# A change to a kernel

A Trainium2 kernel in raw Bass. Each change is traced through the code before it is run; then its result is given, and at the end why.

## The inputs

From the reference program:

~~~python
D_MODEL = 1024
BATCH = 1
SEQ = 256
DEPTH = 2
MLA_HEADS = 8
MLA_NOPE = 64
MLA_ROPE = 32
MLA_QK = MLA_NOPE + MLA_ROPE
MLA_V = 64
MLA_Q_RANK = 384
MLA_KV_RANK = 256
ROPE_BASE = 10000.0
Q_BLOCK = 128
GLA_HEADS = 4
GLA_DK = 64
GLA_DV = 128
GLA_GATE_RANK = 16
GLA_TAU = 16.0
GLA_CHUNK = 64
S5_CH = 512
S5_GROUP = 16
S5_GROUPS = S5_CH // S5_GROUP
S5_STATE = 64
S5_DT_MIN = 0.001
S5_DT_MAX = 0.1
N_BRANCH = 3
BRANCH_W = 512
D_FF = 4 * D_MODEL
EPS = 1e-6
IN_SIZES = (MLA_Q_RANK, MLA_KV_RANK, MLA_ROPE,
            GLA_HEADS * GLA_DK, GLA_HEADS * GLA_DK, GLA_HEADS * GLA_DV, GLA_GATE_RANK, GLA_HEADS * GLA_DV,
            S5_CH,
            N_BRANCH * D_MODEL)
D_IN = sum(IN_SIZES)
DEPTH_2 = 1
HEAD_DIM = 64
HEADS_PER_GROUP = 8
DILATED_GROUPS = ((128, 1), (512, 4), (2048, 16))
N_GROUPS = len(DILATED_GROUPS)
N_ATTN_HEADS = N_GROUPS * HEADS_PER_GROUP
ATTN_W = N_ATTN_HEADS * HEAD_DIM
ATTN_OUT_W = HEADS_PER_GROUP * HEAD_DIM
BLOCK = 128
RMS_EPS = 1e-6
def setup_inputs(seed=0):
    out = dict(first_inputs(seed))
    for name, value in second_inputs(seed + 1).items():
        if name != "x":
            out[name + "_2"] = value
    return out
def setup_inputs(seed=0):
    import zlib
    import numpy as np
    out = dict(_drawn_inputs(seed))
    spreads = {}
    factors = {'mla_q_norm_g': 8.0,
     'mla_kv_norm_g': 8.0,
     'mla_q_head_g': 8.0,
     'mla_k_head_g': 8.0,
     'gla_b_gate': 2.752,
     'gla_out_g': 5.876,
     's5_lam_re': 64.0,
     's5_b_re': 3.423,
     's5_b_im': 3.375,
     's5_c_re': 3.444,
     's5_c_im': 3.448,
     's5_b_glu': 48.772,
     'gate_b': 8.0,
     'rel_bias_table_2': 8.005,
     'b_glu_2': 18.075,
     'b_dw_2': 9.731,
     'b_conv_ln_2': 18.719,
     'b_conv_out_2': 12.407,
     'g_post_ffn_2': 8.524,
     'g_pre_mix_2': 6.216,
     'g_conv_ln_2': 6.663,
     'g_post_mix_2': 7.252}
    for name, (base, spread) in spreads.items():
        noise = np.random.default_rng([zlib.crc32(name.encode()), seed]).standard_normal(out[name].shape)
        drawn = base * np.exp(spread * noise) if base else spread * noise
        out[name] = __import__('jax').numpy.asarray(drawn.astype(out[name].dtype))
    for name, factor in factors.items():
        out[name] = (out[name] * factor).astype(out[name].dtype)
    return out
~~~

## The kernel

This version passes the check below. Parts that the changes do not touch are left out, as marked.

~~~python
import numpy as np
P = 128
T = 256
NT = T // P
DM = 1024
KD = DM // P
DEPTH = 2
HEADS, NOPE, ROPE, VD = 8, 64, 32, 64
QK = NOPE + ROPE
QR, KVR = 384, 256
GH, GDK, GDV, GRANK, CHUNK = 4, 64, 128, 16, 64
S5C, S5G, S5I, S5N = 512, 32, 16, 64
# ... lines 13 to 19 left out
C_GK = C_GQ + GH * GDK
C_GV = C_GK + GH * GDK
# ... lines 22 to 84 left out
        self.s, self.per, self.base = s, per, base
    def __call__(self, l, k):
        return self.per * l + k + self.base
def gate_tile(i):
# ... lines 89 to 95 stand in the diff
    s += [("s5_w_glu", 0, 4, 256 * i, 256) for i in range(2)]
    s += [("mla_w_ukv", 0, 2, 512 * i, 512) for i in range(2)]
    s += [("w_br_s5", 0, 4, 256 * i, 256) for i in range(4)]
    s += gates[16:20]
# ... lines 100 to 104 left out
    down = [[("w_ff2", P * (2 * c + i), 1, 0, DM) for i in range(2)] for c in range(FF // 256)]
# ... lines 106 to 109 left out
def build(nc, A, consts_dram, oneh_dram, where, out_dram, scratch):
# ... lines 111 to 118 left out
    NS = len(SLABS)
# ... lines 120 to 124 left out
    U_Z, U_GV, U_GATE, U_GG, U_UQ, U_GLU, U_QS, U_UKV, U_KS, U_GATE0, U_FF = 0, 10, 12, 20, 21, 25, 27, 31, 37, 41, 45
    def gate_use(u):
        return U_GATE + u if u < 8 else U_GATE0 + u - 8
    NU = U_FF + NCH
    PG_BANKS = 3
    ctx = ExitStack()
    with ctx:
        def sb(name, shape, dt=f32, c=ctx):
            return c.enter_context(nc.sbuf_tensor(name, shape, dt))
        def sem(name):
            return ctx.enter_context(nc.semaphore(name))
# ... lines 136 to 138 left out
        h_hi = sb("h_hi", [P, KD, T], f32r)
        h_lo = sb("h_lo", [P, KD, T], f32r)
        sq = sb("sq", [P, KD, T])
# ... lines 142 to 145 left out
        rs = sb("rs", [P, 2 * T])
# ... lines 147 to 197 left out
        ps = ctx.enter_context(nc.psum_tensor("ps", [P, 8 * 512], f32))
        def bank(i):
            return ps[:, 512 * i:512 * i + 512]
        def pair(i):
            return bank(i).rearrange("p (a t) -> p a t", a=2)
        PG = [bank(i) for i in range(PG_BANKS)]
        PY = bank(3)
        PA = [bank(4 + i) for i in range(4)]
        PAall = ps[:, 2048:4096]
# ... lines 207 to 209 left out
        used = sig("used", NS, 1)
        evac = sig("evac", NU, 1)
# ... lines 212 to 224 left out
        hf_ok = sig("hf_ok", 3)
        hh_ok = sig("hh_ok", 3)
        hl_ok = sig("hl_ok", 3)
# ... lines 228 to 283 left out
        x_end = sig("x_end", 1, 1)
# ... lines 285 to 291 left out
            return cols[p0:p1, at:at + 1]
        def slab_w(i, part):
            w, r0, kt, c0, n = SLABS[i]
            return part[i % RING][:, 0:kt * n].rearrange("p (k n) -> p k n", k=kt)
# ... lines 296 to 303 stand in the diff
        k2 = sb("k2", [P, 12, T], c=second)
        v2 = sb("v2", [P, NT, ATTN_W], c=second)
        BB = sb("BB", [P, 24, 2 * P], c=second)
        Up = sb("Up", [P, KD, CONVW - 1 + T], c=second)
        CA = sb("CA", [P, KD, T], c=second)
        G2 = sb("G2", [P, 2 * KD, T], c=second)
        o2_hi = sb("o2_hi", [P, 4, T], f32r, c=second)
        o2_lo = sb("o2_lo", [P, 4, T], f32r, c=second)
        Sb = [sb(f"Sb{i}", [P, 768], c=second) for i in range(2)]
        PT2 = [sb(f"PT2{i}", [P, 768], c=second) for i in range(2)]
        wc = sb("wc", [P, KD, CONVW], c=second)
        nb2 = sb("nb2", [P, 16], c=second)
        st2 = sb("st2", [P, 64], c=second)
# ... lines 317 to 335 left out
        mx2_ok = sig("mx2_ok", 0)
        p2_ex = sig("p2_ex", 0)
        p2_ok = sig("p2_ok", 0)
        pt2_ps = sig("pt2_ps", 0)
        pt2_ok = sig("pt2_ok", 0)
        pv2_ps = sig("pv2_ps", 0)
        o2h_ok = sig("o2h_ok", 0)
        o2l_ok = sig("o2l_ok", 0)
        conv_ok = sig("conv_ok", 0)
        mu_ps = sig("mu_ps", 0)
        mu_ok = sig("mu_ok", 0)
        xc_ok = sig("xc_ok", 0)
        lsq_ok = sig("lsq_ok", 0)
        ln_ps = sig("ln_ps", 0)
        ln_rs = sig("ln_rs", 0)
        lnf_ok = sig("lnf_ok", 0)
        lnb_ok = sig("lnb_ok", 0)
        ao_ok = sig("ao_ok", 0)
        co_ok = sig("co_ok", 0)
# ... lines 355 to 364 left out
        def col2(name, i=0):
            at = ROWS2[name][0] + i
            return cols[:, at:at + 1]
# ... lines 368 to 376 left out
        S_AT, PT_AT = 2048, 3072
        def o2_ps(pr):
            return reverse(PY[:, 0:T].rearrange("p (n c) -> p n c", c=P))
        def sp_second(sp):
            for i in range(N2):
# ... lines 382 to 389 left out
                if i == 2:
                    sp.wait_ge(x_end.s, x_end(L, 0))
                    sp.dma_start(oneh, oneh_dram[:, 0:384]).then_inc(tab_in.s, 16)
                    sp.dma_start(tabl, oneh_dram[:, 384:408]).then_inc(tab_in.s, 16)
                    sp.wait_ge(tab_in.s, 32)
# ... lines 395 to 397 left out
                    sp.dma_start(wdw, A["w_dw_2"][0]).then_inc(tab_in.s, 16)
                if i == 10:
                    sp.wait_ge(brow_ok.s, 1)
                    sp.dma_start(scratch, brow).then_inc(brow_out.s, 16)
                    sp.wait_ge(brow_out.s, 16)
                    band = bass.AP(scratch.tensor, 0, [[1, P], [384, 24], [1, 2 * P]])
                    sp.dma_start(BB[:, :, :], band).then_inc(bb_in.s, 16)
            sp.wait_ge(fin_ok.s, 1)
            sp.dma_start(out_dram[0].rearrange("(b p) n -> p b n", p=P), out_v).then_inc(stored.s, 16)
            sp.wait_ge(stored.s, 16)
        def pool_second(pool):
            for i in range(N2):
                _, _, kt, _, n = SL2[i]
                pool.wait_ge(hi_done.s, hi_done(L, i + 1))
                pool.wait_ge(used.s, used(L, max(i - RING + 1, 0)))
                nc.gpsimd.tensor_tensor(out=w_lo[i % RING][:, 0:kt * n], in0=raw[i % RING][:, 0:kt * n],
                                        in1=w_hi[i % RING][:, 0:kt * n], op=ALU.subtract).then_inc(lo_done.s, 1)
        def act_second(act):
# ... lines 416 to 418 left out
            def link(ins):
                step[0] += 1
                ins.then_inc(step2_a.s, 1)
                act.wait_ge(step2_a.s, step[0])
            def prep(upto):
                while ready[0] < min(upto, N2):
                    i = ready[0]
                    _, _, kt, _, n = SL2[i]
                    act.wait_ge(loaded[i % RING].s, loaded[i % RING](L, 16 * (i // RING + 1)))
                    act.wait_ge(used.s, used(L, max(i - RING + 1, 0)))
                    A_(w_hi[i % RING][:, 0:kt * n], raw[i % RING][:, 0:kt * n], ACT.Copy).then_inc(hi_done.s, 1)
                    ready[0] += 1
            def evacuate(u, last, writes):
                prep(last + RING)
                act.wait_ge(used.s, used(L, last + 1))
                for n, (o, i, f, kw) in enumerate(writes):
                    ins = A_(o, i, f, **kw)
                    if n == len(writes) - 1:
                        ins.then_inc(evac.s, 1)
            def rms(src, n, dst, eps="eps"):
                act.preload_act_table_set("natural_log_exp_and_others")
                link(A_(dst, src, ACT.Ln, scale=1.0 / n, bias=C(eps)))
                return A_(dst, dst, ACT.Exp, scale=-0.5)
            def pre_norm(k, slab):
                A_(sq[:, :, :], xT[:, :, :], ACT.Square).then_inc(sq_ok.s, 1)
                prep(slab)
                act.wait_ge(ss_ok.s, ss_ok(L, k))
                rms(PA[0][:, 0:T], DM, rs[:, 0:T]).then_inc(rs_ok.s, 1)
                act.wait_ge(hf_ok.s, hf_ok(L, 1 if k == 1 else 4))
                A_(h_hi[:, :, :], sq[:, :, :], ACT.Copy).then_inc(hh_ok.s, 1)
            def post_norm(k):
                A_(sq[:, :, :], PAall.rearrange("p (a t) -> p a t", t=T), ACT.Square).then_inc(post_sq.s, 1)
                act.wait_ge(post_ss.s, k)
                rms(PY[:, 0:T], DM, rs[:, 0:T]).then_inc(post_rs.s, 1)
            act.wait_ge(x_end.s, x_end(L, 0))
            pre_norm(1, 2)
            act.wait_ge(cols2_ok.s, 1)
            for j in range(KD):
# ... lines 457 to 459 left out
                evacuate(V_GLU + j, J_GLU + 2 * j + 1, [
                    (fr[:, j % 2, 0, :], b[:, 0, :], ACT.Identity, dict(bias=col2("b_glu", j))),
                    (fr[:, j % 2, 1, :], b[:, 1, :], ACT.Tanh, dict(scale=0.5, bias=nb2[:, j:j + 1]))])
            act.wait_ge(cols2_ok.s, 2)
            for r, (V0, J0, dst) in enumerate(((V_Q, J_Q, q2), (V_K, J_K, k2))):
                for u in range(6):
                    src = PG[(V0 + u) % 3].rearrange("p (n c) -> p n c", c=P)
                    d = dst[:, 2 * u:2 * u + 2, :].rearrange("p a t -> p (a t)").rearrange("p (n c) -> p n c", c=P)
                    evacuate(V0 + u, J0 + 2 * u + 1, [(d, src if r else reverse(src), ACT.Copy, {})])
            for u in range(6):
                evacuate(V_V + u, J_V + 2 * u + 1,
                         [(v2[:, :, 256 * u:256 * u + 256], pair((V_V + u) % 3), ACT.Copy, {})])
# ... lines 472 to 477 stand in the diff
                A_(Sb[n % 2][:, 0:w], Sb[n % 2][:, 0:w], ACT.Exp, bias=st2[:, 2 + n:3 + n],
                   accum_out=st2[:, 20 + n:21 + n]).then_inc(p2_ex.s, 1)
            def take_pair(pr):
                act.wait_ge(pv2_ps.s, pr + 1)
                A_(o2_hi[:, pr, :].rearrange("p (n c) -> p n c", c=P), o2_ps(pr), ACT.Copy).then_inc(o2h_ok.s, 1)
# ... lines 483 to 513 stand in the diff
            prep(J_FF + 2)
            act.wait_ge(used.s, used(L, J_MO + KD))
            post_norm(1)
            act.wait_ge(post_ok.s, 1)
            pre_norm(2, J_FF + 2)
            for c in range(NC2):
                if c >= 2:
                    act.wait_ge(ff2_ok.s, c - 1)
                u = V_FF + 2 * c
# ... lines 523 to 529 left out
            act.wait_ge(used.s, used(L, N2))
            post_norm(2)
        def dve_second(dve):
            V = nc.vector
            step = [0]
            def link(ins):
                step[0] += 1
                ins.then_inc(step2_d.s, 1)
                dve.wait_ge(step2_d.s, step[0])
            def tt(out, a, b, op):
                return V.tensor_tensor(out=out, in0=a, in1=b, op=op)
            def stt(out, a, s, b, op0, op1):
                return V.scalar_tensor_tensor(out=out, in0=a, scalar=s, in1=b, op0=op0, op1=op1)
            def pre_norm(k, gain):
                dve.wait_ge(rs_ok.s, rs_ok(L, k))
                for j in range(KD):
                    ins = stt(sq[:, j, :], xT[:, j, :], col2(gain, j), rs[:, 0:T], ALU.mult, ALU.mult)
                ins.then_inc(hf_ok.s, 1)
                f = 1 if k == 1 else 4
                dve.wait_ge(hh_ok.s, hh_ok(L, f))
                tt(h_lo[:, :, :], sq[:, :, :], h_hi[:, :, :], ALU.subtract).then_inc(hl_ok.s, 1)
                dve.wait_ge(hl_ok.s, hl_ok(L, f))
# ... lines 552 to 563 left out
            V.tensor_scalar(nb2[:, 8:16], cols[:, a:a + 8], 0.5, None, ALU.mult).then_inc(cols2_ok.s, 1)
# ... lines 565 to 572 left out
            for j in range(KD):
                dve.wait_ge(evac.s, evac(L, V_GLU + j + 1))
                stt(Up[:, j, CONVW - 1:], fr[:, j % 2, 1, :], 1.0, fr[:, j % 2, 0, :], ALU.add, ALU.mult)\
                    .then_inc(glu_ok.s, 1)
            dve.wait_ge(glu_ok.s, KD)
            for j in range(KD):
                link(V.tensor_scalar(CA[:, j, :], Up[:, j, 0:T], wc[:, j, 0:1], None, ALU.mult))
            for k in range(1, CONVW):
                for j in range(KD):
                    ins = stt(CA[:, j, :], Up[:, j, k:k + T], wc[:, j, k:k + 1], CA[:, j, :], ALU.mult, ALU.add)
                link(ins)
# ... lines 584 to 589 stand in the diff
                h = n // 2
                dve.wait_ge(s2_ps.s, n + 1)
                S3 = ps[:, S_AT:S_AT + 3 * w].rearrange("p (g k) -> p g k", g=3)
                bias = BB[:, :, :].rearrange("p (g h) k -> p h g k", g=3)[:, h, :, 2 * P - w:2 * P]
                dst = Sb[b][:, 0:3 * w].rearrange("p (g k) -> p g k", g=3)
                stt(dst, S3, 0.125, bias, ALU.mult, ALU.add).then_inc(s2_rd.s, 1)
                dve.wait_ge(s2_rd.s, n + 1)
                link(V.tensor_reduce(st2[:, b:b + 1], Sb[b][:, 0:3 * w], AX.X, ALU.max))
                V.tensor_scalar(st2[:, 2 + n:3 + n], st2[:, b:b + 1], -1.0, None, ALU.mult).then_inc(mx2_ok.s, 1)
            def normalise(n):
                w = 3 * P * (n % 2 + 1)
                dve.wait_ge(p2_ex.s, n + 1)
                link(V.reciprocal(st2[:, 40 + n:41 + n], st2[:, 20 + n:21 + n]))
                V.tensor_scalar(Sb[n % 2][:, 0:w], Sb[n % 2][:, 0:w], st2[:, 40 + n:41 + n], None, ALU.mult)\
                    .then_inc(p2_ok.s, 1)
            def pair_lo(pr):
                dve.wait_ge(o2h_ok.s, pr + 1)
                o3 = [x[:, pr, :].rearrange("p (n c) -> p n c", c=P) for x in (o2_lo, o2_hi)]
                tt(o3[0], o2_ps(pr), o3[1], ALU.subtract).then_inc(o2l_ok.s, 1)
# ... lines 609 to 645 stand in the diff
            dve.wait_ge(hl_ok.s, hl_ok(L, 3))
            post_norm(1, "g_post_mix")
            pre_norm(2, "g_pre_ffn")
            for c in range(NC2):
                th, gt, up_ = ffb[c % 2]
                dve.wait_ge(evac.s, evac(L, V_FF + 2 * c + 2))
                if c >= 2:
                    dve.wait_ge(used.s, used(L, down2_at(c - 2) + 2))
                link(stt(gt, th, 1.0, gt, ALU.add, ALU.mult))
                link(tt(gt, gt, up_, ALU.mult))
                link(V.tensor_scalar(f_hi[c % 2][:, :, :], gt, 0.5, None, ALU.mult))
                stt(f_lo[c % 2][:, :, :], gt, 0.5, f_hi[c % 2][:, :, :], ALU.mult, ALU.subtract).then_inc(ff2_ok.s, 1)
            post_norm(2, "g_post_ffn")
            dve.wait_ge(fin_ps.s, 1)
            V.tensor_copy(sq[:, :, :].rearrange("p a t -> p (a t)"), PAall).then_inc(fin_ok.s, 1)
        def pe_second(pe):
            MM = nc.tensor.matmul
            ones = C("ones")
            def split_mm(out, w, x, first_k, last_k, skip=False):
                MM(out, w[0], x[0], start=first_k, stop=False, skip_group_check=skip)
                MM(out, w[0], x[1], start=False, stop=False, skip_group_check=skip)
                return MM(out, w[1], x[0], start=False, stop=last_k, skip_group_check=skip)
            def weights(i):
                pe.wait_ge(lo_done.s, lo_done(L, i + 1))
                return slab2(i, w_hi), slab2(i, w_lo)
            def free(u):
                pe.wait_ge(evac.s, evac(L, max(u - PG_BANKS + 1, 0)))
            def product(i, out, c0, x_hi, x_lo):
                wh, wl = weights(i)
                kt = SL2[i][2]
                for k in range(kt):
# ... lines 677 to 682 stand in the diff
                return last
            def tiles(J0, V0, lo, hi):
                for t in range(lo, hi):
                    u = V0 + t // 2
                    if t % 2 == 0:
                        free(u)
                    product(J0 + t, pair(u % 3)[:, t % 2, :], 0, h_hi, h_lo).then_inc(used.s, 1)
            pe.wait_ge(x_end.s, x_end(L, 0))
# ... lines 691 to 693 left out
            pe.wait_ge(sq_ok.s, sq_ok(L, 1))
            sums(sq, KD, PA[0][:, 0:T]).then_inc(ss_ok.s, 1)
            pe.wait_ge(hl_ok.s, hl_ok(L, 1))
# ... lines 697 to 703 left out
            tiles(J_GLU, V_GLU, 4, 16)
            tiles(J_Q, V_Q, 0, 12)
            tiles(J_K, V_K, 0, 12)
            for t in range(12):
                u = V_V + t // 2
# ... lines 709 to 721 stand in the diff
                rr_ = slice(64 * (h % 2), 64 * (h % 2) + 64)
                if n:
                    pe.wait_ge(s2_rd.s, n)
                for g in range(3):
                    t = (8 * g + h) // 2
                    at = S_AT + w * g
# ... lines 728 to 733 stand in the diff
                h, b = n // 2, n % 2
                w = P * (b + 1)
                if n + 1 < 16:
                    scores(n + 1)
                pe.wait_ge(p2_ok.s, n + 1)
                if n:
                    pe.wait_ge(pt2_ok.s, n)
                for i in range(3 * (b + 1)):
# ... lines 742 to 748 stand in the diff
                m = 3 * (b + 1)
                for i in range(m):
                    g, kb = i // (b + 1), i % (b + 1)
                    c = HD2 * (8 * g + h)
                    last = MM(PY[64 * (h % 2):64 * (h % 2) + 64, P * b:P * b + P], v2[:, kb, c:c + HD2],
                              PT2[b][:, P * i:P * i + P], start=i == 0, stop=i == m - 1)
                if n % 4 == 3:
                    last.then_inc(pv2_ps.s, 1)
            pe.wait_ge(o2l_ok.s, 4)
            for s in range(4):
# ... lines 759 to 772 stand in the diff
            pe.wait_ge(post_sq.s, 1)
            sums(sq, KD, PY[:, 0:T]).then_inc(post_ss.s, 1)
            pe.wait_ge(sq_ok.s, sq_ok(L, 2))
            sums(sq, KD, PA[0][:, 0:T]).then_inc(ss_ok.s, 1)
            pe.wait_ge(hl_ok.s, hl_ok(L, 4))
            def up(c):
                for s in range(2):
                    u = V_FF + 2 * c + s
                    free(u)
                    for m in range(2):
                        product(up2_at(c) + 2 * s + m, pair(u % 3)[:, m, :], 0, h_hi, h_lo).then_inc(used.s, 1)
            up(0)
            for c in range(NC2):
# ... lines 786 to 788 left out
                if c == 0:
                    pe.wait_ge(rs_ok.s, rs_ok(L, 2))
                for k in range(2):
                    wh, wl = weights(down2_at(c) + k)
# ... lines 793 to 797 left out
                    last.then_inc(used.s, 1)
            pe.wait_ge(post_sq.s, 2)
            sums(sq, KD, PY[:, 0:T]).then_inc(post_ss.s, 1)
# ... lines 801 to 806 left out
        def y_take(dve, l, g, stt):
            dve.wait_ge(y_ps.s, y_ps(l, g + 1))
            stt(sq[:, g, :], Z[:, Z_SU + g, :], col("s5_d", g), PY[:, 0:T], ALU.mult, ALU.add)\
# ... lines 810 to 812 left out
        def _(sp):
            sp.wait_ge(rows_zero.s, 1)
            sp.dma_start(cst[:, :], consts_dram).then_inc(consts_in.s, 16)
            xv = sq[:, :, :].rearrange("p a t -> p (a t)").rearrange("p (b n) -> p b n", b=NT)
# ... lines 817 to 822 stand in the diff
                        if name.startswith("s5_lam"):
                            src = src.rearrange("o (j g) n -> (o j) (g n)", g=2)
                        elif name == "s5_d":
# ... lines 826 to 830 left out
                        sp.dma_start(rows[at:at + n, 0:src.shape[1]], src).then_inc(vec_in.s, 16)
                    sp.dma_start(dtr[:, 0:2], A["s5_log_dt"][one].rearrange("o (j g) -> (o j) g", g=2))\
                      .then_inc(vec_in.s, 16)
                    sp.dma_start(wg, A["gla_w_gate"][one].rearrange("o r n -> (o r) n")).then_inc(vec_in.s, 16)
                def load(i):
                    w, r0, kt, c0, n = SLABS[i]
# ... lines 837 to 843 stand in the diff
                                mat = A[name][one].rearrange("o (j g) n i -> (o g) n j i", g=2)[g]
                                sp.dma_start(Bn[64 * g:64 * g + 64, r, :, :], mat).then_inc(mat_in.s, 16)
                        for r, name in enumerate(("s5_c_re", "s5_c_im")):
                            mat = A[name][one].rearrange("o (q g) i n -> (o g i) q n", q=4)
                            sp.dma_start(Cn[:, r, :, :], mat).then_inc(mat_in.s, 16)
                    sp.dma_start(slab_w(i, raw), src).then_inc(loaded[i % RING].s, 16)
# ... lines 850 to 853 left out
            sp_second(sp)
        @block.gpsimd
        def _(pool):
            with pool.Fori(0, DEPTH) as l:
                for i in range(NS):
                    _, _, kt, _, n = SLABS[i]
                    pool.wait_ge(hi_done.s, hi_done(l, i + 1))
                    pool.wait_ge(used.s, used(l, max(i - RING + 1, 0)))
# ... lines 862 to 866 left out
        def _(act):
            step = [0]
            def link(ins, l):
                step[0] += 1
                ins.then_inc(act_step.s, 1)
                act.wait_ge(act_step.s, act_step(l, step[0]))
# ... lines 873 to 875 left out
            with act.Fori(0, DEPTH) as l:
                step[0] = 0
                ready = [0]
                def prep(upto):
                    while ready[0] < min(upto, NS):
                        i = ready[0]
                        _, _, kt, _, n = SLABS[i]
                        act.wait_ge(loaded[i % RING].s, loaded[i % RING](l, 16 * (i // RING + 1)))
                        act.wait_ge(used.s, used(l, max(i - RING + 1, 0)))
                        A_(w_hi[i % RING][:, 0:kt * n], raw[i % RING][:, 0:kt * n], ACT.Copy)\
                            .then_inc(hi_done.s, 1)
                        ready[0] += 1
                def evacuate(u, last, writes):
                    prep(last + RING)
                    act.wait_ge(used.s, used(l, last + 1))
                    for n, (o, i, f, kw) in enumerate(writes):
                        ins = A_(o, i, f, **kw)
                        if n == len(writes) - 1:
                            ins.then_inc(evac.s, 1)
                def rms(src_ps, n, dst, p1=P):
                    link(A_(dst, src_ps, ACT.Ln, scale=1.0 / n, bias=C("eps", 0, p1)), l)
                    return A_(dst, dst, ACT.Exp, scale=-0.5)
                def norm_part(k, slab):
                    A_(sq[:, :, :], xT[:, :, :], ACT.Square).then_inc(sq_ok.s, 1)
                    prep(slab)
                    act.wait_ge(ss_ok.s, ss_ok(l, k + 1))
                    rms(PA[0][:, 0:T], DM, rs[:, 0:T]).then_inc(rs_ok.s, 1)
                act.wait_ge(xt_ok.s, 1)
                act.wait_ge(x_end.s, x_end(l, 0))
                act.wait_ge(vec_in.s, vec_in(l, vec_in.per))
                A_(dtr[:, 0:2], dtr[:, 0:2], ACT.Exp).then_inc(dt_row.s, 1)
                norm_part(0, 2)
                act.wait_ge(hf_ok.s, hf_ok(l, 1))
                A_(h_hi[:, :, :], sq[:, :, :], ACT.Copy).then_inc(hh_ok.s, 1)
                for u in range(10):
# ... lines 911 to 917 left out
                    if u == 4:
                        act.wait_ge(evac.s, evac(l, 5))
                        act.wait_ge(hl_ok.s, hl_ok(l, 1))
                        A_(sq[:, 0:5, :], Z[:, Z_CQ:Z_CQ + 5, :], ACT.Square).then_inc(lat_sq.s, 1)
# ... lines 922 to 943 left out
                def gate(u):
                    b = pair(gate_use(u) % 3)
                    evacuate(gate_use(u), gate_slab(2 * u + 1), [
                        (G[:, gate_tile(2 * u + i), :], b[:, i, :], ACT.Identity,
                         dict(bias=col("gate_b", gate_tile(2 * u + i)))) for i in range(2)])
# ... lines 949 to 1036 left out
                def exps(n):
                    pr, b = n // 2, n % 2
                    act.wait_ge(mx_ok.s, mx_ok(l, n + 1))
                    w = P * (b + 1)
                    for hh in range(2):
                        ins = A_(Pb[n % 2][:, hh * w:hh * w + w], PA[n % 2][:, hh * w:hh * w + w], ACT.Exp,
                                 bias=st[:, 8 + 2 * n + hh:9 + 2 * n + hh], scale=QK ** -0.5,
                                 accum_out=st[:, 24 + 2 * n + hh:25 + 2 * n + hh])
                    ins.then_inc(p_ex.s, 1)
                def take_pair(pr):
                    act.wait_ge(pv_ps.s, pv_ps(l, pr + 1))
                    A_(o_hi[:, pr, :], PY[:, 0:T], ACT.Copy).then_inc(oh_pair.s, 1)
# ... lines 1049 to 1087 left out
        def _(dve):
# ... lines 1089 to 1091 left out
            def link(ins):
                step[0] += 1
                ins.then_inc(dve_step.s, 1)
                dve.wait_ge(dve_step.s, dve_step(lay[0], step[0]))
            def tt(out, a, b, op):
                return V.tensor_tensor(out=out, in0=a, in1=b, op=op)
            def stt(out, a, s, b, op0, op1):
                return V.scalar_tensor_tensor(out=out, in0=a, scalar=s, in1=b, op0=op0, op1=op1)
# ... lines 1100 to 1116 left out
            with dve.Fori(0, DEPTH) as l:
# ... lines 1118 to 1356 left out
                def normalise(n):
                    w = P * (n % 2 + 1)
                    dve.wait_ge(p_ex.s, p_ex(l, n + 1))
                    link(V.reciprocal(st[:, 40 + 2 * (n % 2):42 + 2 * (n % 2)], st[:, 24 + 2 * n:26 + 2 * n]))
                    for hh in range(2):
                        v = Pb[n % 2][:, hh * w:hh * w + w]
                        c = 40 + 2 * (n % 2) + hh
                        ins = V.tensor_scalar(v, v, st[:, c:c + 1], None, ALU.mult)
                    ins.then_inc(p_ok.s, 1)
                def pair_lo(pr):
                    dve.wait_ge(oh_pair.s, oh_pair(l, pr + 1))
                    split_lo(o_lo[:, pr, :], PY[:, 0:T], o_hi[:, pr, :]).then_inc(ol_pair.s, 1)
# ... lines 1369 to 1378 left out
                dve.wait_ge(hh_ok.s, hh_ok(l, 2))
                stt(h_lo[:, :, :], G[:, 0:KD, :], 0.5, h_hi[:, :, :], ALU.mult, ALU.subtract).then_inc(hl_ok.s, 1)
                dve.wait_ge(used.s, used(l, I_OUT + KD))
# ... lines 1382 to 1385 left out
                for c in range(NCH):
                    f = fr[:, c % 2, :, :]
                    dve.wait_ge(evac.s, evac(l, U_FF + c + 1))
                    if c >= 2:
                        dve.wait_ge(used.s, used(l, down_at(c - 2) + 2))
# ... lines 1391 to 1393 left out
                dve.wait_ge(used.s, used(l, NS))
                tt(xT[:, :, :], xT[:, :, :], PAall.rearrange("p (a t) -> p a t", t=T), ALU.add)\
                    .then_inc(x_end.s, 1)
                dve.wait_ge(x_end.s, x_end(l, 1))
# ... lines 1398 to 1400 left out
        def _(pe):
            MM = nc.tensor.matmul
            def split_mm(out, w, x, first_k, last_k, skip=False):
                a = MM(out, w[0], x[0], start=first_k, stop=False, skip_group_check=skip)
                MM(out, w[0], x[1], start=False, stop=False, skip_group_check=skip)
                return MM(out, w[1], x[0], start=False, stop=last_k, skip_group_check=skip)
# ... lines 1407 to 1409 left out
            def free(l, u):
                pe.wait_ge(evac.s, evac(l, max(u - PG_BANKS + 1, 0)))
            def product(l, i, out, c0, n, x_hi, x_lo, x0=0, kt=None):
                wh, wl = slab_w(i, w_hi), slab_w(i, w_lo)
                kt = kt or SLABS[i][2]
                for k in range(kt):
# ... lines 1416 to 1421 stand in the diff
            for j in range(KD):
                for b in range(NT):
                    last = nc.tensor.transpose(PAall[:, T * j + P * b:T * j + P * b + P],
                                               xv[:, b, P * j:P * j + P], C("ident"))
            last.then_inc(xt_ps.s, 1)
            with pe.Fori(0, DEPTH) as l:
                ones = C("ones")
                def sums(x, n, out, p1=P):
                    for j in range(n):
                        last = MM(out, ones[0:p1, 0:p1], x[:, j, :], start=j == 0, stop=j == n - 1)
                    return last
                def gates(lo, hi):
                    for i in range(lo, hi):
# ... lines 1435 to 1438 left out
                        product(l, gate_slab(i), pair(u % 3)[:, i % 2, :], 0, P, h_hi, h_lo).then_inc(used.s, 1)
# ... lines 1440 to 1446 left out
                sums(sq, KD, PA[0][:, 0:T]).then_inc(ss_ok.s, 1)
                pe.wait_ge(hl_ok.s, hl_ok(l, 1))
                for t, (c0, n) in enumerate(Z_COLS):
# ... lines 1450 to 1453 left out
                    out = pair((U_Z + t // 2) % 3)[0:n, t % 2, :]
                    product(l, i, out, 0, n, h_hi, h_lo).then_inc(used.s, 1)
                    if t == 11:
                        pe.wait_ge(lat_sq.s, lat_sq(l, 1))
                        sums(sq, 3, PA[0][:, 0:T])
                        sums(sq[:, 3:5, :], 2, PA[0][:, T:2 * T]).then_inc(lat_ss.s, 1)
                for t in range(4):
                    i = I_GV + t
# ... lines 1462 to 1473 stand in the diff
                        i = first_slab + s
                        weights(l, i)
                        for m in range(2):
                            last = product(l, i, pair(4 + s)[:, m, :], P * m, P, x_hi, x_lo)
                        last.then_inc(used.s, 1)
# ... lines 1479 to 1527 left out
                for s in range(4):
# ... lines 1529 to 1533 left out
                    last.then_inc(used.s, 1)
                pe.wait_ge(ol_ok.s, ol_ok(l, 2))
                for s in range(2):
# ... lines 1537 to 1541 left out
                    last.then_inc(used.s, 1)
                head_sums(qsq, U_QS)
                for s in range(2):
                    i = I_UKV + s
                    wh, wl = weights(l, i)
# ... lines 1547 to 1553 left out
                    for b in range(NT):
                        tb = slice(P * b, P * b + P)
# ... lines 1556 to 1621 left out
                def scores(n):
                    pr, b = n // 2, n % 2
# ... lines 1624 to 1634 left out
                for n in range(8):
                    pr, b = n // 2, n % 2
# ... lines 1637 to 1651 left out
                    if b == 0 and n:
                        pe.wait_ge(ol_pair.s, ol_pair(l, pr))
# ... lines 1654 to 1663 left out
                pe.wait_ge(hl_ok.s, hl_ok(l, 2))
                for m in range(KD):
                    i = I_OUT + m
                    weights(l, i)
                    last = product(l, i, PAall[:, T * m:T * m + T], 0, P, h_hi, h_lo).then_inc(used.s, 1)
                pe.wait_ge(sq_ok.s, sq_ok(l, 2))
                sums(sq, KD, PA[0][:, 0:T]).then_inc(ss_ok.s, 1)
                pe.wait_ge(hl_ok.s, hl_ok(l, 3))
                def up(c):
                    for m in range(2):
# ... lines 1674 to 1677 left out
                        product(l, i, pair((U_FF + c) % 3)[:, m, :], 0, P, h_hi, h_lo).then_inc(used.s, 1)
                up(0)
                for c in range(NCH):
# ... lines 1681 to 1685 left out
                    for k in range(2):
                        i = down_at(c) + k
                        wh, wl = weights(l, i)
# ... lines 1689 to 1693 left out
                        last.then_inc(used.s, 1)
# ... lines 1695 to 1697 left out
HD2, ATTN_W, CONVW, FFN2 = 64, 1536, 31, 2816
# ... lines 1699 to 1719 left out
        a[33 * g + np.where(ok, bucket, 32), np.arange(383)] = 1.0
        a[33 * g + 32, 384 + 8 * g:384 + 8 * g + 8] = -1e30
    return a
def second_slabs():
# ... lines 1724 to 1733 stand in the diff
    down = [[("w_ffn_out", P * (2 * c + i), 1, 0, DM) for i in range(2)] for c in range(FFN2 // 256)]
    s += up[0]
    for c in range(len(up)):
        s += (up[c + 1] if c + 1 < len(up) else []) + down[c]
# ... lines 1738 to 1741 left out
_INS = ['x', 'norm1_g', 'w_in', 'mla_q_norm_g', 'mla_w_uq', 'mla_kv_norm_g', 'mla_w_ukv', 'mla_q_head_g',
# ... lines 1743 to 1766 left out
~~~

## The check

Each version is built for the chip and then run in the instruction-level simulator with its race detector on. The run must end, and the outputs must be finite and agree with the reference within bounds. A version can fail by a data race, a semaphore race, a deadlock, NaN or inf, wrong values, a read of memory that it has not written, or a refusal by the build. The simulator fills memory that was never written with NaN and refuses most reads of bytes that still belong to an earlier tile.

## Change 1, to the kernel above

~~~diff
--- before.py
+++ after.py
@@ -89,7 +89,7 @@
     return KD * (2 - i // KD) + i % KD
 def first_slabs():
     s = [("w_in", 0, KD, c, n) for c, n in Z_COLS]
-    s += [("w_in", 0, KD, C_GV + P * i, P) for i in range(4)]
+    s += [("w_in", 4 * P * (i % 2), 4, C_GV + 256 * (i // 2), 256) for i in range(4)]
     gates = [("w_in", 0, KD, C_GATE + P * gate_tile(i), P) for i in range(24)]
     s += gates[:16]
     s += [("mla_w_uq", 0, 3, 2 * QK * i, 2 * QK) for i in range(4)]
@@ -296,8 +296,8 @@
         SL2 = second_slabs()
         N2 = len(SL2)
         L = DEPTH
-        J_GLU, J_Q, J_K, J_V, J_GATE, J_AO, J_CO, J_MO, J_FF = 0, 16, 28, 40, 52, 68, 72, 80, 88
-        V_GLU, V_Q, V_K, V_V, V_GATE, V_FF = 0, 8, 14, 20, 26, 34
+        J_GLU, J_Q, J_K, J_V, J_GATE, J_CO, J_AO, J_MO, J_FF = 0, 16, 28, 40, 52, 68, 76, 80, 88
+        V_GLU, V_Q, V_K, V_V, V_GATE, V_CO, V_FF = 0, 8, 14, 20, 26, 34, 38
         NC2 = FFN2 // 256
         second = ExitStack()
         q2 = sb("q2", [P, 12, T], c=second)
@@ -472,6 +472,25 @@
             def gate(u):
                 evacuate(V_GATE + u, J_GATE + 2 * u + 1,
                          [(G2[:, 2 * u:2 * u + 2, :], pair((V_GATE + u) % 3), ACT.Tanh, dict(scale=0.5))])
+            for u in range(6):
+                gate(u)
+            act.wait_ge(mu_ps.s, 1)
+            A_(rs[:, T:2 * T], PY[:, 0:T], ACT.Copy, scale=1.0 / DM).then_inc(mu_ok.s, 1)
+            act.wait_ge(xc_ok.s, 1)
+            A_(sq[:, :, :], CA[:, :, :], ACT.Square).then_inc(lsq_ok.s, 1)
+            gate(6)
+            act.wait_ge(ln_ps.s, 1)
+            rms(PY[:, 0:T], DM, rs[:, 0:T], "eps_ln").then_inc(ln_rs.s, 1)
+            gate(7)
+            prep(J_CO + 2)
+            act.wait_ge(lnf_ok.s, 1)
+            for j in range(KD):
+                A_(sq[:, j, :], CA[:, j, :], ACT.Tanh, scale=0.5, bias=nb2[:, 8 + j:9 + j])
+            for j in range(KD):
+                ins = A_(CA[:, j, :], CA[:, j, :], ACT.Identity, bias=col2("b_conv_ln", j))
+            ins.then_inc(lnb_ok.s, 1)
+            act.wait_ge(hf_ok.s, hf_ok(L, 2))
+            A_(h_hi[:, :, :], CA[:, :, :], ACT.Copy, scale=0.5).then_inc(hh_ok.s, 1)
             def exps(n):
                 w = 3 * P * (n % 2 + 1)
                 act.wait_ge(mx2_ok.s, n + 1)
@@ -483,31 +502,20 @@
             exps(0)
             for n in range(16):
                 w = 3 * P * (n % 2 + 1)
-                if n + 1 < 16:
-                    exps(n + 1)
                 if n % 4 == 0 and n:
                     take_pair(n // 4 - 1)
                 act.wait_ge(pt2_ps.s, n + 1)
                 A_(PT2[n % 2][:, 0:w], ps[:, PT_AT:PT_AT + w], ACT.Copy).then_inc(pt2_ok.s, 1)
-                if n % 2 == 1:
-                    gate(n // 2)
+                if n + 1 < 16:
+                    exps(n + 1)
+                if n % 4 == 3:
+                    u = n // 4
+                    b = pair((V_CO + u) % 3)
+                    evacuate(V_CO + u, J_CO + 2 * u + 1, [
+                        (CA[:, 2 * u + i, :], b[:, i, :], ACT.Identity, dict(bias=col2("b_conv_out", 2 * u + i)))
+                        for i in range(2)])
             take_pair(3)
-            prep(J_AO + 4)
-            act.wait_ge(mu_ps.s, 1)
-            A_(rs[:, T:2 * T], PY[:, 0:T], ACT.Copy, scale=1.0 / DM).then_inc(mu_ok.s, 1)
-            act.wait_ge(xc_ok.s, 1)
-            A_(sq[:, :, :], CA[:, :, :], ACT.Square).then_inc(lsq_ok.s, 1)
-            act.wait_ge(ln_ps.s, 1)
-            rms(PY[:, 0:T], DM, rs[:, 0:T], "eps_ln").then_inc(ln_rs.s, 1)
-            prep(J_CO + 2)
-            act.wait_ge(lnf_ok.s, 1)
-            for j in range(KD):
-                A_(sq[:, j, :], CA[:, j, :], ACT.Tanh, scale=0.5, bias=nb2[:, 8 + j:9 + j])
-            for j in range(KD):
-                ins = A_(CA[:, j, :], CA[:, j, :], ACT.Identity, bias=col2("b_conv_ln", j))
-            ins.then_inc(lnb_ok.s, 1)
-            act.wait_ge(hf_ok.s, hf_ok(L, 2))
-            A_(h_hi[:, :, :], CA[:, :, :], ACT.Copy, scale=0.5).then_inc(hh_ok.s, 1)
+            prep(J_AO + 4 + 2)
             prep(J_MO + 2)
             act.wait_ge(hf_ok.s, hf_ok(L, 3))
             A_(h_hi[:, :, :], G2[:, 0:KD, :], ACT.Copy, scale=0.5).then_inc(hh_ok.s, 1)
@@ -584,6 +592,18 @@
             for j in range(KD):
                 ins = V.tensor_scalar(CA[:, j, :], CA[:, j, :], 0.5, col2("b_dw", j), ALU.mult, ALU.add)
             ins.then_inc(conv_ok.s, 1)
+            dve.wait_ge(mu_ok.s, 1)
+            tt(CA[:, :, :], CA[:, :, :], rs[:, T:2 * T].unsqueeze(1).to_broadcast([P, KD, T]), ALU.subtract)\
+                .then_inc(xc_ok.s, 1)
+            dve.wait_ge(xc_ok.s, 1)
+            dve.wait_ge(ln_rs.s, 1)
+            for j in range(KD):
+                ins = stt(CA[:, j, :], CA[:, j, :], col2("g_conv_ln", j), rs[:, 0:T], ALU.mult, ALU.mult)
+            ins.then_inc(lnf_ok.s, 1)
+            dve.wait_ge(lnb_ok.s, 1)
+            stt(CA[:, :, :], sq[:, :, :], 1.0, CA[:, :, :], ALU.add, ALU.mult).then_inc(hf_ok.s, 1)
+            dve.wait_ge(hh_ok.s, hh_ok(L, 2))
+            stt(h_lo[:, :, :], CA[:, :, :], 0.5, h_hi[:, :, :], ALU.mult, ALU.subtract).then_inc(hl_ok.s, 1)
             def maxima(n):
                 b = n % 2
                 w = P * (b + 1)
@@ -609,37 +629,21 @@
             dve.wait_ge(bb_in.s, 16)
             maxima(0)
             for n in range(16):
+                normalise(n)
                 if n + 1 < 16:
                     if n >= 1:
                         dve.wait_ge(pt2_ps.s, n)
                     maxima(n + 1)
-                normalise(n)
                 if n % 4 == 0 and n:
                     pair_lo(n // 4 - 1)
             pair_lo(3)
-            dve.wait_ge(mu_ok.s, 1)
-            tt(CA[:, :, :], CA[:, :, :], rs[:, T:2 * T].unsqueeze(1).to_broadcast([P, KD, T]), ALU.subtract)\
-                .then_inc(xc_ok.s, 1)
-            dve.wait_ge(xc_ok.s, 1)
-            dve.wait_ge(ln_rs.s, 1)
-            for j in range(KD):
-                ins = stt(CA[:, j, :], CA[:, j, :], col2("g_conv_ln", j), rs[:, 0:T], ALU.mult, ALU.mult)
-            ins.then_inc(lnf_ok.s, 1)
-            dve.wait_ge(lnb_ok.s, 1)
-            stt(CA[:, :, :], sq[:, :, :], 1.0, CA[:, :, :], ALU.add, ALU.mult).then_inc(hf_ok.s, 1)
-            dve.wait_ge(hh_ok.s, hh_ok(L, 2))
-            stt(h_lo[:, :, :], CA[:, :, :], 0.5, h_hi[:, :, :], ALU.mult, ALU.subtract).then_inc(hl_ok.s, 1)
+            g, gc = G2[:, 0:KD, :], G2[:, KD:2 * KD, :]
+            dve.wait_ge(evac.s, evac(L, V_CO + 4))
+            stt(gc, gc, 1.0, CA[:, :, :], ALU.add, ALU.mult).then_inc(co_ok.s, 1)
+            dve.wait_ge(co_ok.s, 1)
             dve.wait_ge(used.s, used(L, J_AO + 4))
-            g, gc = G2[:, 0:KD, :], G2[:, KD:2 * KD, :]
             stt(g, g, 1.0, PAall.rearrange("p (a t) -> p a t", t=T), ALU.add, ALU.mult).then_inc(ao_ok.s, 1)
             dve.wait_ge(ao_ok.s, 1)
-            link(V.tensor_scalar(gc, gc, 1.0, None, ALU.add))
-            dve.wait_ge(used.s, used(L, J_CO + KD))
-            for j in range(KD):
-                ins = stt(G2[:, KD + j, :], PAall[:, T * j:T * j + T], col2("b_conv_out", j), G2[:, KD + j, :],
-                          ALU.add, ALU.mult)
-            ins.then_inc(co_ok.s, 1)
-            dve.wait_ge(co_ok.s, 1)
             tt(g, g, gc, ALU.add).then_inc(hf_ok.s, 1)
             dve.wait_ge(hh_ok.s, hh_ok(L, 3))
             stt(h_lo[:, :, :], g, 0.5, h_hi[:, :, :], ALU.mult, ALU.subtract).then_inc(hl_ok.s, 1)
@@ -677,6 +681,14 @@
                     last = split_mm(out, (wh[:, k, c0:c0 + P], wl[:, k, c0:c0 + P]),
                                     (x_hi[:, k, :], x_lo[:, k, :]), k == 0, k == kt - 1)
                 return last
+            def token_major(out, wh, wl, half):
+                for b in range(NT):
+                    tb = slice(P * b, P * b + P)
+                    for k in range(4):
+                        last = split_mm(out[:, b, :], (h_hi[:, 4 * half + k, tb], h_lo[:, 4 * half + k, tb]),
+                                        (wh[:, k, :], wl[:, k, :]), half == 0 and k == 0 and b == 0,
+                                        half == 1 and k == 3, skip=True)
+                return last
             def sums(x, n, out):
                 for j in range(n):
                     last = MM(out, ones, x[:, j, :], start=j == 0, stop=j == n - 1)
@@ -709,13 +721,7 @@
                 wh, wl = weights(J_V + t)
                 if t % 2 == 0:
                     free(u)
-                for b in range(NT):
-                    out = pair(u % 3)[:, b, P * (t % 2):P * (t % 2) + P]
-                    tb = slice(P * b, P * b + P)
-                    for k in range(KD):
-                        last = split_mm(out, (h_hi[:, k, tb], h_lo[:, k, tb]), (wh[:, k, :], wl[:, k, :]),
-                                        k == 0, k == KD - 1)
-                last.then_inc(used.s, 1)
+                token_major(pair(u % 3), wh, wl, t % 2).then_inc(used.s, 1)
             def scores(n):
                 h, b = n // 2, n % 2
                 w = P * (b + 1)
@@ -728,6 +734,13 @@
                     last = MM(ps[:, at:at + w], q2[rr_, t, P * b:P * b + P], k2[rr_, t, 0:w],
                               start=True, stop=True)
                 last.then_inc(s2_ps.s, 1)
+            tiles(J_GATE, V_GATE, 0, 12)
+            pe.wait_ge(conv_ok.s, 1)
+            sums(CA, KD, PY[:, 0:T]).then_inc(mu_ps.s, 1)
+            tiles(J_GATE, V_GATE, 12, 14)
+            pe.wait_ge(lsq_ok.s, 1)
+            sums(sq, KD, PY[:, 0:T]).then_inc(ln_ps.s, 1)
+            tiles(J_GATE, V_GATE, 14, 16)
             pe.wait_ge(evac.s, evac(L, V_V + 6))
             scores(0)
             for n in range(16):
@@ -742,7 +755,10 @@
                     last = nc.tensor.transpose(ps[:, PT_AT + P * i:PT_AT + P * i + P], Sb[b][:, P * i:P * i + P],
                                                C("ident"))
                 last.then_inc(pt2_ps.s, 1)
-                tiles(J_GATE, V_GATE, n, n + 1)
+                if n % 2:
+                    if n == 1:
+                        pe.wait_ge(hl_ok.s, hl_ok(L, 2))
+                    tiles(J_CO, V_CO, n // 2, n // 2 + 1)
                 pe.wait_ge(pt2_ok.s, n + 1)
                 if n % 4 == 0 and n:
                     pe.wait_ge(o2l_ok.s, n // 4)
@@ -759,14 +775,7 @@
                 for m in range(2):
                     last = product(J_AO + s, pair(4 + s)[:, m, :], P * m, o2_hi, o2_lo)
                 last.then_inc(used.s, 1)
-            pe.wait_ge(conv_ok.s, 1)
-            sums(CA, KD, PY[:, 0:T]).then_inc(mu_ps.s, 1)
-            pe.wait_ge(lsq_ok.s, 1)
-            sums(sq, KD, PY[:, 0:T]).then_inc(ln_ps.s, 1)
-            pe.wait_ge(hl_ok.s, hl_ok(L, 2))
             pe.wait_ge(ao_ok.s, 1)
-            for m in range(KD):
-                product(J_CO + m, PAall[:, T * m:T * m + T], 0, h_hi, h_lo).then_inc(used.s, 1)
             pe.wait_ge(hl_ok.s, hl_ok(L, 3))
             for m in range(KD):
                 product(J_MO + m, PAall[:, T * m:T * m + T], 0, h_hi, h_lo).then_inc(used.s, 1)
@@ -817,6 +826,7 @@
             sp.dma_start(xv, A["x"][0].rearrange("(b p) n -> p b n", p=P)).then_inc(x_in.s, 16)
             with sp.Fori(0, DEPTH) as l:
                 one = bass.ds(l, 1)
+                layer_ready = x_end(l, 0)
                 def vectors():
                     for name, (at, n) in ROWS.items():
                         src = A[name][one]
@@ -837,7 +847,7 @@
                     src = A[w][one, r0:r0 + kt * P, c0:c0 + n].rearrange("o (k p) n -> (o p) k n", p=P)
                     sp.wait_ge(lo_done.s, lo_done(l, max(i - RING + 1, 0)))
                     if i == 3:
-                        sp.wait_ge(x_end.s, x_end(l, 0))
+                        sp.wait_ge(x_end.s, layer_ready)
                     if i == 4:
                         for r, name in enumerate(("s5_b_re", "s5_b_im")):
                             for g in range(2):
@@ -1416,6 +1426,14 @@
                     last = split_mm(out, (wh[:, k, c0:c0 + n], wl[:, k, c0:c0 + n]),
                                     (x_hi[:, x0 + k, :], x_lo[:, x0 + k, :]), k == 0, k == kt - 1)
                 return last
+            def token_major(out, wh, wl, half):
+                for b in range(NT):
+                    tb = slice(P * b, P * b + P)
+                    for k in range(4):
+                        last = split_mm(out[:, b, :], (h_hi[:, 4 * half + k, tb], h_lo[:, 4 * half + k, tb]),
+                                        (wh[:, k, :], wl[:, k, :]), half == 0 and k == 0 and b == 0,
+                                        half == 1 and k == 3, skip=True)
+                return last
             pe.wait_ge(consts_in.s, 16)
             pe.wait_ge(x_in.s, 16)
             xv = sq[:, :, :].rearrange("p a t -> p (a t)").rearrange("p (b n) -> p b n", b=NT)
@@ -1462,12 +1480,7 @@
                     wh, wl = weights(l, i)
                     if t % 2 == 0:
                         free(l, U_GV + t // 2)
-                    for b in range(NT):
-                        out = pair((U_GV + t // 2) % 3)[:, b, P * (t % 2):P * (t % 2) + P]
-                        tb = slice(P * b, P * b + P)
-                        for k in range(KD):
-                            last = split_mm(out, (h_hi[:, k, tb], h_lo[:, k, tb]), (wh[:, k, :], wl[:, k, :]),
-                                            k == 0, k == KD - 1)
+                    last = token_major(pair((U_GV + t // 2) % 3), wh, wl, t % 2)
                     last.then_inc(used.s, 1)
                 def branch(first_slab, x_hi, x_lo):
                     for s in range(4):
@@ -1724,10 +1737,11 @@
     s = []
     for j in range(KD):
         s += [("w_in", 0, KD, 3 * ATTN_W + P * j, P), ("w_in", 0, KD, 3 * ATTN_W + DM + P * j, P)]
-    s += [("w_in", 0, KD, P * i, P) for i in range(36)]
+    s += [("w_in", 0, KD, P * i, P) for i in range(24)]
+    s += [("w_in", 4 * P * (i % 2), 4, 2 * ATTN_W + 256 * (i // 2), 256) for i in range(12)]
     s += [("w_in", 0, KD, 3 * ATTN_W + 2 * DM + P * i, P) for i in range(16)]
+    s += [("w_conv_out", 0, KD, P * i, P) for i in range(KD)]
     s += [("w_attn_out", 0, 4, 256 * i, 256) for i in range(4)]
-    s += [("w_conv_out", 0, KD, P * i, P) for i in range(KD)]
     s += [("w_mix_out", 0, KD, P * i, P) for i in range(KD)]
     up = [[("w_ffn_in", 0, KD, FFN2 * g + P * (2 * c + i), P) for g in range(2) for i in range(2)]
           for c in range(FFN2 // 256)]
~~~

### Trace

**Step 1. The hunks in order.**
- `first_slabs`: the four GV slabs become 4 k-tiles by 256 columns.
- Constants: J_CO=68, J_AO=76, and V_CO=34, V_FF=38 (was 34).
- ACT: gates 0..7 and the conv layer norm (CA, sq, rs, PY, h_hi) move before attention. In the loop, `exps(n+1)` follows the PT2 copy. CO goes through PG banks into CA by `evac`.
- DVE: layer norm moves before `maxima(0)`, `normalise(n)` moves before `maxima(n+1)`, and the final mixing reads CA.
- - PE: `token_major`; V tiles; gate tiles and sums moved; CO tiles at odd n; CO into PAall removed.
- SP: `layer_ready = x_end(l, 0)`.
- First program: GV through `token_major`. `second_slabs`: V slabs reshaped, conv_out placed before attn_out.

**Step 2. Slab shapes and order.** A V or GV slab now holds 4*256 = 1024 elements per partition, the same as 8*128, so the ring slots still fit. Counts: 16 GLU, 24 Q/K (16..39), 12 V (40..51), 16 gates (52..67), 8 conv_out (68..75), 4 attn_out (76..79), MO from 80. These agree with the J constants. The first program loads rows `r0:r0 + kt * P`. The second loader's lines are left out; `w_ffn_out` slabs already carry nonzero r0.

**Step 3. `token_major` values.** For t=0: rows 0..511, columns 0..255, h tiles 0..3. For t=1: rows 512..1023, same columns, h tiles 4..7. t=2 moves to column 256. The output `pair(...)[:, b, :]` is 256 columns of token block b, the layout the old two 128-column writes made. One `used` increment per slab remains.

**Step 4. Does the missing start at b=1 accumulate onto stale data?** Start is true only for half 0, k 0, b 0, first of three matmuls. The Trainium skill's PSUM page says that this clears the written bits of the whole 2 KiB bank in the written quadrants (all four here). Columns 256..511 therefore have clear bits, and the first b=1 matmul overwrites. The later ones add. Half 1 has no start, and no other group enters that bank until `free` for u+3. Stops fall on k=3 of half 1 for both b, with `skip=True`. The sum is right.

**Step 5. Gate phase on PE and ACT.** PE gate tile 0 has u=26, `free` needs evac 24. After tiles 0..11, PE waits `conv_ok`. ACT evacuates gates 0..5, then waits `mu_ps`. DVE's convolution needs GLU evacuations, the taps in `wc` and its own links, none of them behind the gate tiles, so `conv_ok` arrives. PE sums CA to PY; ACT copies into rs upper half, `mu_ok`; DVE subtracts, `xc_ok`; ACT squares into sq, `lsq_ok`. PE runs tiles 12, 13 (u=32, needs evac 30, present). If slab 65 were not prepared yet, `gate(6)` prepares it after `lsq_ok` with no dependence on `ln_ps`. Then PE sums sq, `ln_ps`; ACT does rms and `gate(7)`, whose `prep` can supply tiles 14, 15. No cycle.

**Step 6. Do early h_hi and h_lo writes hit the gate tiles?** `gate(7)` waits for used J_GATE+16 = 68, so all gate products are complete before ACT writes h_hi. DVE writes h_lo only after `hh_ok(L, 2)`. PE reads both for CO after `pe.wait_ge(hl_ok.s, hl_ok(L, 2))` at n=1. Closed.

**Step 7. PY.** ACT reads the mean before `mu_ok`, and PE rewrites it after `lsq_ok`, later still. The Ln read of PY is linked to completion. The first PV write waits `pt2_ok` 1, issued after that link. An earlier hidden user of PY on DVE would be ordered by `conv_ok`, one on ACT by the evacuations.

**Step 8. Attention, first trips.** PE scores(0) needs evac 26. DVE `maxima(0)` signals s2_rd 1, mx2 1; ACT exps(0), p2_ex 1; PE scores(1) needs s2_rd 1; DVE normalise(0), p2_ok 1. PE transposes, pt2_ps 1. ACT copies PT2, then exps(1) needs mx2 2, from `maxima(1)` needing s2_ps 2, already issued. At n=1 DVE normalises 1, waits pt2_ps 1, then overwrites Sb[0], whose transposes are done. PE's CO tile follows pt2_ps 2, so it does not hold up the transposes of n=0 and n=1.

**Step 9. n=3, 7, 15 with CO.** At n=3 PE has issued scores(4), signalled pt2_ps 4 and runs tile 1. ACT copies, gets mx2 5, then evacuates u=34 after used 70. At n=7 the tile uses slab 71. If it were unprepared, ACT reaches its evacuation without needing that tile: pt2_ps 8 and scores(8) both precede the tile. At n=15 slab 75 gives used 76 and ACT ends with evac 38. `free(36)` needs evac 34 and `free(37)` is evac 35, met at n=3.
At n=4 ACT takes pair 0 (pv2_ps 1) before pt2_ps 5; DVE gives o2l_ok 1 after `maxima(5)`, whose scores PE issued first; PE waits o2l_ok 1 only before PV. No circle.

**Step 10. Banks in the loop.** Scores occupy 2048..2815 (banks 4, 5), transposes 3072..3839 (banks 6, 7), PY bank 3, CO banks 1, 2, 0, 1. Transposes of n wait `pt2_ok` n; scores of n+1 wait s2_rd n+1. CO evacuation waits used for both halves of its bank. PT2[n%2] is rewritten after pt2_ps n+1, later than PV n-2 on the in-order PE. No pair overlaps.

**Step 11. Is CA rewritten while still read?** DVE's last layer-norm read of CA is the h_lo instruction that signals hl_ok 2. ACT's first CO write waits used 70, produced by PE after hl_ok 2. DVE reads CA after evac V_CO+4 = 38. The new bias comes from `cols`, after `cols2_ok` 2 on ACT.

**Step 12. Removed waits.** The wait for used J_CO+8 is carried by evac 38. `co_ok` and `ao_ok` order gc and g before `tt`. AO writes banks 4..7 after pt2_ok 16 and o2l_ok 4; MO writes PAall after `ao_ok` 1 and hl_ok 3. h_hi for MO is written after hf_ok 3, which follows evac 38, so CO reads are finished. Values: (tanh+1)*(conv + bias), as before. All operands are SBUF, or one PSUM tensor for g.

**Step 13. Preparation at the tail.** `prep(J_AO + 4 + 2)` is 82. Slab 81 needs used 82-RING, reachable by AO slabs since o2l_ok 4 needs only `take_pair(3)`, which precedes it. FF starts at V 38, contiguous with CO.

**Step 14. G2 and sq written earlier.** Layouts of `wdw`, `brow` and `oneh` are left out. The band DMA waits happen on SP before slab 11, and gates are slabs 52 and later. GLU evacuations precede the gates. Printed lines show no reader left behind.

**Step 15. `layer_ready`.** It is built inside the `Fori` from the current l, and l does not change within the trip. The threshold is unchanged.

**Step 16. Weighing.** No fault follows. The riskiest new access is ACT's write of conv output into CA during attention, closed by used 70 behind hl_ok 2; next is the single-start bank, closed by the bank-wide clear. Left-out buffer aliases and loader lines leave some doubt. The forecast is a pass.

Verdict before the run: it passes the check (chance of passing: 85 in 100).

### Result

The version passed the check.

## Why change 1 passed

A near version deadlocked:

~~~text
DeadlockException: Deadlock detected!
simulate(): machine quiescent with 50 timeline(s) still parked — deadlock:
  core 0 I-13016: parked on SemWait { wait: SyncWait { sync_type: semaphore, id: 204, ant_name: Some("lsq_ok"), wait_mode: sem_ge_imm, wait_value: Some(1), wait_reg: None }, receive_overhead_ns: 29 }
  core 0 I-1370: parked on SemWait { wait: SyncWait { sync_type: semaphore, id: 104, ant_name: Some("lo_done"), wait_mode: sem_ge_imm, wait_value: Some(349), wait_reg: None }, receive_overhead_ns: 0 }
[cut]
~~~

From that version to this one:

~~~diff
--- before.py
+++ after.py
@@ -470,13 +470,17 @@
                 evacuate(V_V + u, J_V + 2 * u + 1,
                          [(v2[:, :, 256 * u:256 * u + 256], pair((V_V + u) % 3), ACT.Copy, {})])
-            for u in range(8):
+            def gate(u):
                 evacuate(V_GATE + u, J_GATE + 2 * u + 1,
                          [(G2[:, 2 * u:2 * u + 2, :], pair((V_GATE + u) % 3), ACT.Tanh, dict(scale=0.5))])
+            for u in range(6):
+                gate(u)
             act.wait_ge(mu_ps.s, 1)
             A_(rs[:, T:2 * T], PY[:, 0:T], ACT.Copy, scale=1.0 / DM).then_inc(mu_ok.s, 1)
             act.wait_ge(xc_ok.s, 1)
             A_(sq[:, :, :], CA[:, :, :], ACT.Square).then_inc(lsq_ok.s, 1)
+            gate(6)
             act.wait_ge(ln_ps.s, 1)
             rms(PY[:, 0:T], DM, rs[:, 0:T], "eps_ln").then_inc(ln_rs.s, 1)
+            gate(7)
             prep(J_CO + 2)
             act.wait_ge(lnf_ok.s, 1)
~~~

The place where this could most easily have broken is the crossing of the gate tiles with the layer norm.

PE runs `tiles(J_GATE, V_GATE, 12, 14)`, then `pe.wait_ge(lsq_ok.s, 1)`, and only later `tiles(J_GATE, V_GATE, 14, 16)`. In the near version ACT ran `for u in range(8)` before its `mu_ps` wait. Its u=7 evacuation first calls `prep(last + RING)`, whose last slab needs used 67, and then waits for used 68 (J_GATE+16), so it needs tiles 14 and 15. PE issues those only after `lsq_ok`, which ACT raises only after all eight evacuations. Each waits for the other.

The message shows `lsq_ok` parked at 1. The cut log does not print ACT's wait, so the `used` side is read from the code. The parked `lo_done` 349 is likely the stalled slab ring.

Here ACT stops at `for u in range(6)`. `gate(5)` needs used 64, from tiles 0 to 11, all ahead of PE's mean sum. `gate(6)` needs used 66, from tiles 12 and 13, ahead of PE's `lsq_ok` wait. `gate(7)` follows `ln_ps`, which PE raises before tiles 14 and 15. The rule comes from the code: a wait must not need work that its partner issues only after a signal still ahead of that wait.

The trace in hindsight. Step 5 decided it: it walked `mu_ps`, `lsq_ok`, `gate(6)`, `ln_ps` and `gate(7)` in both queues and found no cycle. Step 6 gives the key number, used 68 for `gate(7)`.

Recounted: `free` at u=26 needs evac 24, at u=32 evac 30; V_CO+4 is 38; CO banks are 1, 2, 0, 1.

Step 14 rests on left-out lines, as does step 7's remark on a hidden PY user. Steps 5 and 13 argue without a printed RING. Step 2's loader for the second program was unseen. The pass settles these doubts for the simulator only; a chip was not run.

To carry over. When one engine's evacuations are interleaved with a handshake to PE, compute for each evacuation the `used` count it needs and check that PE issues that tile before any wait on a signal the evacuating engine raises only later.
